# A change to a kernel

A Trainium2 kernel in raw Bass. Each change is traced through the code before it is run; then its result is given, and at the end why.

## The inputs

From the reference program:

~~~python
D_MODEL = 1024
BATCH = 1
SEQ = 1024
DEPTH = 1
D_CONV = D_MODEL
CONV_A_WIDTH = 31
D_RNN = 1536
N_RNN_HEADS = 16
RNN_HEAD_DIM = D_RNN // N_RNN_HEADS
CONV_B_WIDTH = 4
LRU_C = 8.0
D_FF = 4 * D_MODEL
EPS = 1e-6
SPLITS = (D_CONV, D_CONV, D_RNN, D_RNN, D_MODEL, D_MODEL)
D_IN = sum(SPLITS)
CHUNK = 64
GROUP_W = 512
N_GROUPS = 3
D_MIX = N_GROUPS * GROUP_W
H_A = 4
DH_A = GROUP_W // H_A
CONV_K = 4
POOL_WINDOWS = (2, 4, 8, 16)
N_POOL = len(POOL_WINDOWS)
DC_B = GROUP_W // N_POOL
H_C = 4
DH_C = GROUP_W // H_C
N_MEM = 256
_SIZES = (2 * GROUP_W, GROUP_W, GROUP_W, GROUP_W, 2 * H_A, GROUP_W, GROUP_W, GROUP_W, GROUP_W)
N_IN = sum(_SIZES)
_OFFS = tuple(int(v) for v in np.cumsum(_SIZES)[:-1])
_drawn_inputs = setup_inputs
def setup_inputs(seed=0):
    out = dict(first_inputs(seed))
    for name, value in second_inputs(seed + 1).items():
        if name != "x":
            out[name + "_2"] = value
    return out
def setup_inputs(seed=0):
    import zlib
    import numpy as np
    out = dict(_drawn_inputs(seed))
    spreads = {}
    factors = {'g_mix': 4.681,
     'conv_a_b': 3.622,
     'ln_g': 16.255,
     'ln_b': 26.858,
     'b_rg_a': 8.0,
     'b_rg_x': 8.0,
     'g_mlp': 3.041,
     'conv_b_2': 40.015,
     'mem_norm_g_2': 8.0,
     'mlstm_norm_g_2': 4.378,
     'pool_scale_2': 4.824}
    for name, (base, spread) in spreads.items():
        noise = np.random.default_rng([zlib.crc32(name.encode()), seed]).standard_normal(out[name].shape)
        drawn = base * np.exp(spread * noise) if base else spread * noise
        out[name] = __import__('jax').numpy.asarray(drawn.astype(out[name].dtype))
    for name, factor in factors.items():
        out[name] = (out[name] * factor).astype(out[name].dtype)
    return out
~~~

## The kernel

This version passes the check below. Parts that the changes do not touch are left out, as marked.

~~~python
import concourse.bass as bass
from concourse import mybir
from contextlib import ExitStack
F32 = mybir.dt.float32
F32R = mybir.dt.float32r
ALU = mybir.AluOpType
ACT = mybir.ActivationFunctionType
P = 128
HALF = 512
KB = 1024
SEQ = 1024
D = 1024
D_RNN = 1536
HEADS, HEAD = 16, 96
TAPS_A, TAPS_B = 31, 4
# ... lines 16 to 21 left out
TAPS_C = 4
# ... lines 23 to 25 left out
DT = D // P
# ... lines 27 to 36 left out
ROWS = sum(n for _, n in PARAMS)
assert ROWS == 4 * P
NG, GT = D_RNN // (3 * P), 3
NR = D_RNN // P
# ... lines 41 to 43 left out
NP, PAIR = NT // 2, 2 * P
PAD_A, PAD_B, PAD_C, PAD_U = TAPS_A - 1, TAPS_B - 1, TAPS_C - 1, 16
SCALE = float(HD) ** -0.5
class Points:
# ... lines 48 to 60 left out
    def at(self, *point):
        if self.rehearsing and point not in self.known:
            return next(iter(self.sems.values())), 0
        sem, value = self.known[point]
        return self.sems[sem], value
    def now(self, sem, back=0):
        return self.sems[sem], self.count[sem] - back
# ... lines 68 to 70 left out
    def wait_ge(self, sem, value):
        if self.past.get(id(sem), 0) < value:
            self.engine.wait_ge(sem, value)
            self.past[id(sem)] = value
# ... lines 75 to 83 left out
        before, self.names[i] = self.names[i], name
        return i, before
def build_program(nc, A, out):
    ctx = ExitStack()
    with ctx:
# ... lines 89 to 96 left out
        def sb(name, where, offset, shape, dt=F32):
            n = 4
            for s in shape[1:]:
                n *= s
            assert region[where] + offset + n <= ends[where], name
            return nc.alloc_sbuf_tensor_at(name, shape, dt, offset=region[where] + offset)
# ... lines 103 to 105 left out
        cut = lambda half: slice(half * HALF, (half + 1) * HALF)
        par = sb("par", "const", 0, [P, ROWS])
# ... lines 108 to 113 left out
        small = sb("small", "const", 4896, [P, 192])
# ... lines 115 to 122 left out
        offsets, row = {}, 0
# ... lines 124 to 126 left out
        C = lambda name, j: par[:, offsets[name] + j:offsets[name] + j + 1]
        CH = lambda name, j: parh[:, offsets[name] + j:offsets[name] + j + 1]
# ... lines 129 to 136 left out
        blocks, number = [], {}
# ... lines 138 to 146 left out
        EARLY, STAGED = 2, 5
        MIX = [("ya", 0), ("ya", 1), ("ya", 2), ("sa", 5), ("ya", 3), ("sa", 6), ("ya", 4), ("sa", 7), ("ya", 5), ("ya", 6), ("ya", 7)]
        FIRST = [("xb", 0, 0), ("gb", 0, 0), ("gb", 0, 1)]
        for kind, g, t in FIRST + [("xb", 0, 1), ("xb", 0, 2)]:
# ... lines 151 to 170 left out
        for kind, j in [("sa", j) for j in range(STAGED)] + MIX:
# ... lines 172 to 215 left out
        def weight_views(k):
            _, kt, cols = blocks[k]
            n = kt * cols
            return (whi[k % 3][:, 0:n].rearrange("p (k c) -> p k c", k=kt),
# ... lines 220 to 226 stand in the diff
        yb = [sb(f"yb{j}", "y", 4096 * j, [P, SEQ]) for j in range(DT)]
        o = 0
        xb_in = sb("xb_in", "g", o, [P, SEQ + 32]); o += 4 * (SEQ + 32)
        v = [sb(f"v{t}", "g", o + 4096 * t, [P, SEQ]) for t in range(GT)]; o += 4096 * GT
# ... lines 231 to 234 left out
        nsp8 = small[:, 144:144 + NR]
        def gate_pieces(g, n):
            w = (A["w_rg_a"][0], A["w_rg_x"][0])[n]
            for a, c in PAIRS:
                for q in range(4):
                    r0, r1 = max(q * HEAD, a * P), min((q + 1) * HEAD, (a + 1) * P)
                    c0, c1 = max(q * HEAD, c * P), min((q + 1) * HEAD, (c + 1) * P)
                    if r0 < r1 and c0 < c1:
# ... lines 243 to 256 stand in the diff
        xcols = [sb(f"xcols{n}", "g", 64 * KB + 2048 * n, [P, HALF]) for n in range(2)]
        squares = [sb(f"squares{n}", "g", 68 * KB + 2048 * n, [P, HALF]) for n in range(2)]
        h2 = pair("h2", "g", 0, DT)
        factor = sb("factor", "g", 64 * KB, [P, SEQ])
        tmp = [sb(f"tmp{n}", "g", 68 * KB + 2048 * n, [P, HALF]) for n in range(2)]
        ff = pair("ff", "h", 0, DT)
        GG, GF2 = small[:, 64:72], gcol[:, :].rearrange("p (j n) -> p j n", n=2)
        g_final, norm_g = (par[:, offsets[n]:offsets[n] + DT] for n in ("g_final", "norm_g_2"))
        mem_in = sb("mem_in", "g", 24 * KB, [P, NM, D])
        mem_sq = sb("mem_sq", "g", 32 * KB, [P, D])
        mn = pair("mn", "g", 8 * KB, DT, N_MEM)
        km = sb("km", "g", 0, [P, NH, N_MEM])
        vm = sb("vm", "g", 4 * KB, [P, NM, GROUP])
        sqm = [sb(f"sqm{n}", "g", 36 * KB + 4096 * n, [P, SEQ]) for n in range(2)]
        square_sum = [sb(f"square_sum{n}", "g", 44 * KB + 4096 * n, [P, SEQ]) for n in range(2)]
        tmp2 = [sb(f"tmp_2_{n}", "g", 72 * KB + 2048 * n, [P, HALF]) for n in range(4)]
        h3 = pair("h3", "h", 0, DT)
        y1 = x1
        row = [sb(f"row{n}", "g", (8 + 17 + 8) * KB + 4096 * n, [P, SEQ]) for n in range(5)]
        R = lambda n: row[n][0:NH, :]
        chunks = lambda n: row[n][0:NH, :].rearrange("p (c t) -> p c t", t=P)
        bias = small[:, 80:82]
        mm4, mp4 = small[0:NH, 84:92], small[0:NH, 92:100]
# ... lines 280 to 282 left out
        uw = [sb(f"uw{n}", "g", 8 * KB + 4224 * n, [P, PAD_U + SEQ]) for n in range(3)]
        zb = sb("zb", "g", 8 * KB + 4224 * 3, [P, SEQ])
        yp = pair("yp", "g", 25 * KB, NH)
        qc = sb("qc", "g", 8 * KB, [P, SEQ])
        zc = sb("zc", "g", 12 * KB, [P, SEQ])
        pr = [sb(f"pr{n}", "g", 16 * KB + 2048 * n, [P, 2, N_MEM]) for n in range(NT // 2)]
# ... lines 289 to 295 left out
        both = lambda p: slice(p * PAIR, (p + 1) * PAIR)
# ... lines 297 to 327 left out
        points = Points({n: ctx.enter_context(nc.semaphore(n)) for n in signals}
                        | {f"{n}_landed": ctx.enter_context(nc.semaphore(f"{n}_landed")) for n in landings})
        up, at, now = points.up, points.at, points.now
        place = {}
        def sync(sp):
            w = Once(sp)
            loaded = [0]
            def landed(name, *point):
                return up(f"{name}_landed", *point, by=16)
            def ahead(k):
                while loaded[0] <= min(k + 1, last_block):
                    i = loaded[0]
                    loaded[0] += 1
                    pieces, kt, cols = blocks[i]
                    view = raw[i % 2][:, 0:kt * cols].rearrange("p (k c) -> p k c", k=kt)
                    if i >= 2:
                        w.wait_ge(*at("w", i - 2))
                    if i == number["gates"]:
                        w.wait_ge(*at("cleared"))
                    for n, ((c0, c1), src) in enumerate(pieces):
                        point = [("raw", i)] if n == len(pieces) - 1 else []
                        sp.dma_start(view[:, :, c0:c1], src).then_inc(*landed(f"raw{i % 2}", *point))
            def load_x(half, j):
                sp.dma_start(x_in[:, j:j + 2, cut(half)], x_t[:, j:j + 2, cut(half)]).then_inc(*landed(f"x{half}_{j}", ("x_in", j, half)))
            def load_gates(g):
                for n in range(2):
# ... lines 354 to 357 left out
                    for m, (dst, src) in enumerate(pieces):
                        point = [("gate_w", g, n)] if m == len(pieces) - 1 else []
                        sp.dma_start(dst, src).then_inc(*landed(f"gate{n}", *point))
            for j in range(0, DT, 2):
                load_x(0, j)
            sp.dma_start(ident[:], A["ident"]).then_inc(*landed("ident", ("ident",)))
            sp.dma_start(par[:], A["par"]).then_inc(*landed("par", ("par_in",)))
            ahead(0)
            for j in range(0, DT, 2):
                load_x(1, j)
# ... lines 368 to 376 stand in the diff
                    spill(2 * g - 2)
                    spill(2 * g - 1)
                ahead(number["yb", g, 3] + 1)
            w.wait_ge(*at(f"vg{NG - 1}_lo", GT - 1, 1))
            w.wait_ge(*at("gate", NG - 1, GT - 1, 1, 1))
            for j in range(KEPT):
                w.wait_ge(*at("spilled", j))
                sp.dma_start(uc[j][:], uc_dram[j]).then_inc(*landed(f"uc{j}", ("reloaded", j)))
            ahead(number["ya", DT - 1] + 3)
            for j in range(DT):
                ahead(number["wo", j] + 2)
                for half in range(2):
                    if j:
                        w.wait_ge(*at("x1", j - 1, half))
                    else:
                        w.wait_ge(*at("un_lo", DT - 1, 1))
                        w.wait_ge(*at("mixed", DT - 1, 1))
                    sp.dma_start(xcols[half][:], x_t[:, j, cut(half)]).then_inc(
                        *landed(f"xc{half}", ("xcols", j, half)))
            ahead(number["w1", FC - 1, DT - 1] + 2)
            w.wait_ge(*at("w1", FC - 1, DT - 1, 1))
            sp.dma_start(mem_in[:], A["mem_2"][0].rearrange("(t p) d -> p t d", p=P)).then_inc(*landed("mem", ("mem_in",)))
            ahead(number["kv", 2 * NH - 1] + 2)
            sp.dma_start(bias[0:NH, 0:1], A["b_gates_2"][:, 0:NH].rearrange("l n -> n l")).then_inc(*landed("bias"))
            sp.dma_start(bias[32:32 + NH, 0:1], A["b_gates_2"][:, NH:2 * NH].rearrange("l n -> n l")).then_inc(
                *landed("bias", ("bias",)))
            ahead(number["gates"] + 2)
            w.wait_ge(*at("m_row"))
            sp.dma_start(rows_dram[0], R(1)).then_inc(*landed("row_out"))
            w.wait_ge(*at("nb_row"))
            sp.dma_start(rows_dram[1], R(4)).then_inc(*landed("row_out"))
            sp.dma_start(mp_dram, mp4).then_inc(*landed("row_out", ("rows_out",)))
            w.wait_ge(*at("rows_out"))
            sp.dma_start(mprev[:].rearrange("p (h c) -> p h c", h=NH), mp_dram.partition_broadcast(P)).then_inc(
                *landed("mp", ("mprev",)))
            sp.dma_start(rcnt[:], A["rcnt"]).then_inc(*landed("rcnt", ("rcnt",)))
            for g in range(NH):
                ahead(number["za", g] + 2)
                w.wait_ge(*at("za_gate", g, 1))
                sp.dma_start(sz_dram[g], work[g % 2][:, 0:SEQ]).then_inc(*landed(f"sz_out{g % 2}", ("sz_out", g)))
            w.wait_ge(*at("za", NH - 1, 1))
            for p in range(NP):
                sp.dma_start(mb[:, :, both(p)], rows_dram[0, :, both(p)].partition_broadcast(P)).then_inc(*landed(f"mb{p}", ("mb", p)))
                sp.dma_start(nb[:, :, both(p)], rows_dram[1, :, both(p)].partition_broadcast(P)).then_inc(*landed(f"nb{p}", ("nb", p)))
            ahead(last_block)
            def gate_load(p):
# ... lines 423 to 425 left out
                sp.dma_start(sz[:, :, both(p)], sz_dram[:, :, both(p)].rearrange("h p t -> p h t")).then_inc(
                    *landed(f"sz_in{p}", ("sz", p)))
            def store(t):
                w.wait_ge(*at("x3", t))
                sp.dma_start(out_rows[:, t, :], x3[t % 2][:]).then_inc(*landed(f"out{t % 2}", ("stored", t)))
            for c in range(NT):
                if c % 2 == 0:
                    gate_load(c // 2)
                if c == 0:
                    sp.dma_start(last_raw[:], w_out2[0:GROUP, 3 * PAIR:4 * PAIR].rearrange("(k p) c -> p k c", p=P)).then_inc(
                        *landed("last", ("last_raw",)))
                    sp.dma_start(grow[:], A["final_norm_g_2"].partition_broadcast(P)).then_inc(*landed("gain", ("gain",)))
# ... lines 438 to 444 left out
        def tensor(pe):
# ... lines 446 to 460 left out
            def block_product(k, name, right, right_name, half, c=0, kt=DT, k0=0, stop=True, used=True):
# ... lines 462 to 464 left out
                cs = slice(c * P, (c + 1) * P)
# ... lines 466 to 488 left out
            def x_sums(half):
                b = bank("x_sums", half)
                w.wait_ge(*at("x_total", DT - 1, half))
                for q in range(4):
                    last = pe.matmul(b[:, q:q + 1], x_total[half][:, q * P:(q + 1) * P], ones[:, 0:1], start=True, stop=True)
                last.then_inc(*up("pe_done", ("x_sum", half)))
            def x_spread(half):
# ... lines 496 to 504 stand in the diff
                        hi, lo = weight_views(k)
                        w.wait_ge(*at("w", k))
                        point = [(*key, half)] + ([("used", k)] if half else []) if n == DT - 1 else None
                        three_products(b[:], (hi[:, n, :], lo[:, n, :]), (h[0][n][:, cut(half)], h[1][n][:, cut(half)]), n == 0, point)
            def gate_tile(g, c):
                rows_ = [a for a, cc in PAIRS if cc == c]
                for n in range(2):
                    w.wait_ge(*at("gate_w", g, n))
                    for half in range(2):
                        b = bank("gate", g, c, n, half)
                        for m, a in enumerate(rows_):
# ... lines 516 to 518 left out
                        last.then_inc(*up("pe_done", ("gate", g, c, n, half)))
            def conv_blocks(j):
                block(("va", j), h, "h")
                block(("ga", j), h, "h")
# ... lines 523 to 531 stand in the diff
            for g in range(NG):
                for t in range(1 if g else 2, GT):
                    block(("gb", g, t), h, "h")
                if g + 1 < NG:
# ... lines 536 to 544 left out
                else:
# ... lines 546 to 550 left out
                    for j in range(EARLY):
                        block(("sb", j), h, "h")
                for c4 in range(4):
                    add_block(("yb", g, c4), vg, f"vg{g}", GT)
            sum_users = ring.names[4:]
            ring.names, ring.turn = ring.names[:4], 0
            def mean_sum(j):
                w.wait_ge(*(at("reloaded", j) if j < KEPT else at("uc", j)))
                for half in range(2):
                    if j == 0:
                        w.wait_ge(*at("free", *sum_users[half]))
                    sum_into(mean_banks[half], j, uc[j][:, cut(half)], ("mean_sum", j, half))
            for j in range(EARLY, DT):
# ... lines 564 to 787 left out
        def scalar(act):
            w = Once(act)
            split = [0]
            def ahead(k):
                while split[0] <= min(k, last_block):
                    i = split[0]
                    split[0] += 1
                    raw_, hi, _ = weight_tiles(i)
                    w.wait_ge(*at("raw", i))
                    if i >= 3:
                        w.wait_ge(*at("used", i - 3))
                    act.activation(hi, raw_, ACT.Copy).then_inc(*up("w_hi_done", ("w_hi", i)))
            def did(*point):
                return up("act_done", *point)
            def bank(*name):
                return banks[place[name]]
            def split_hi(name, hi, source, scale=1.0):
                act.activation(hi, source, ACT.Copy, scale=scale).then_inc(*did(name))
# ... lines 806 to 830 stand in the diff
                for half in halves:
                    w.wait_ge(*at("xb", g, t, half))
                    w.wait_ge(*(at("xb_conv", j - 1) if j else at("xb_pad")))
                    act.activation(xb_in[:, PAD_B + half * HALF:PAD_B + (half + 1) * HALF], bank("xb", g, t, half)[:], ACT.Identity,
                                   bias=C("b_in", Z_XB // P + j)).then_inc(*did(("xb_in", j, half), ("free", "xb", g, t, half)))
                if 1 in halves:
                    ahead(number["xb", g, t] + 3)
            def gb_tile(g, t, halves=(0, 1)):
# ... lines 839 to 848 left out
                w.wait_ge(*now("act_done"))
                if t:
                    w.wait_ge(*(at("gelu", j - 1)))
                elif g:
                    w.wait_ge(*at(f"vg{g - 1}_lo", GT - 1, 1))
                act.activation(T1[:], G[t][:], ACT.Square, scale=2.0 * 0.044715 ** 0.5).then_inc(*did(("G_square", j)))
                w.wait_ge(*at("G_cubic", j))
                act.activation(T1[:], T1[:], ACT.Tanh, scale=2.0 * 0.7978845608028654).then_inc(*did(("G_tanh", j)))
            def gate_tile(g, c):
# ... lines 858 to 876 left out
                    act.activation(bank("gate", g, c, 0, half)[:], T1[:, cut(half)], ACT.Exp, scale=nsp8[:, j:j + 1],
                                   bias=nsp8[:, j:j + 1]).then_inc(*did(("a_square", j, half)))
                w.wait_ge(*now("act_done"))
# ... lines 880 to 897 stand in the diff
                    act.activation(b[:], b[:], ACT.Tanh, bias=CH("b_in", Z_GA // P + j), scale=0.5).then_inc(*did(("ga_tanh", j, half)))
                ahead(number["ga", j] + 3)
            def sb_tile(j):
# ... lines 901 to 905 left out
            def sa_tile(j):
                for half in range(2):
                    w.wait_ge(*at("sa", j, half))
                    w.wait_ge(*(at("mixed", j - STAGED, half) if j >= STAGED else at("uc", DT - 1)))
                    w.wait_ge(*at("yb", NG - 1, 3, 1, 1))
                    act.activation(sa[j][:, cut(half)], bank("sa", j, half)[:], ACT.Tanh, bias=CH("b_in", Z_SA // P + j),
                                   scale=0.5).then_inc(*did(("sa_tanh", j, half), ("free", "sa", j, half)))
                ahead(number["sa", j] + 3)
            w.wait_ge(*at("par"))
# ... lines 915 to 923 left out
            w.wait_ge(*at("lam_min"))
            act.activation(small[:, 32:32 + NR], small[:, 16:16 + NR], ACT.Exp).then_inc(*did(("lam_exp",)))
            for g in range(NG):
# ... lines 927 to 947 stand in the diff
                    ahead(number["yb", g, c4] + 3)
            for j in range(EARLY, DT):
                sb_tile(j)
            for j in range(DT):
                for half in range(2):
                    at_sq = 2 * j + half
                    w.wait_ge(*at("centred", j, half))
                    w.wait_ge(*(at("var_sum", (at_sq - 4) // 2, half) if at_sq >= 4 else at("yb", NG - 1, 3, 1, 1)))
                    act.activation(sq[at_sq % 4][:], uc[j][:, cut(half)], ACT.Square).then_inc(*did(("sq", j, half)))
# ... lines 957 to 962 left out
            for half in range(2):
                for j in range(DT + 1):
                    if j < DT:
# ... lines 966 to 968 left out
                        elif half:
                            w.wait_ge(*at("silu", DT - 2 + j, 0))
                        act.activation(mean_banks[j % 2][:], uc[j][:, cut(half)], ACT.Tanh, bias=CH("ln_b", j), scale=0.5).then_inc(
                            *did(("z_tanh", j, half)))
                        w.wait_ge(*now("act_done"))
                        act.activation(uc[j][:, cut(half)], uc[j][:, cut(half)], ACT.Identity, bias=CH("ln_b", j), scale=0.5).then_inc(
                            *did(("z_half", j, half)))
                    if j:
                        w.wait_ge(*at("silu", j - 1, half))
                        split_hi(("un_hi", j - 1, half), un[0][j - 1][:, cut(half)], uc[j - 1][:, cut(half)])
                    if (half, j) in SA_AT_SILU:
                        sa_tile(2 + SA_AT_SILU.index((half, j)))
            def split_mix(j):
                w.wait_ge(*at("mixed", j, 1))
                w.wait_ge(*at("sa", DT - 1, 1))
# ... lines 984 to 996 left out
            for j in range(DT):
                ahead(number["wo", j] + 2)
                for half in range(2):
# ... lines 1000 to 1002 left out
                    if j:
                        w.wait_ge(*(at("square_total", j - 1, half) if j > 1 else at("mixed", DT - 1, 1)))
                        act.activation(squares[half][:], x1[j][:, cut(half)], ACT.Square).then_inc(*did(("squares", j, half)))
                    else:
                        w.wait_ge(*at("var", half))
                        act.activation(sum_banks[half][:], x1[j][:, cut(half)], ACT.Square).then_inc(*did(("squares", j, half)))
            def stat_square(j):
                w.wait_ge(*at("x2", j, 1))
                w.wait_ge(*(at("square_sums", j - 2) if j >= 2 else at("w1", FC - 1, DT - 1, 1)))
                to = sqm[j % 2] if j else square_sum[0]
                act.activation(to[:], x1[j][:], ACT.Square).then_inc(*did(("sqm", j)))
            for f in range(FC):
                for j in range(DT):
# ... lines 1016 to 1020 left out
                    for half in range(2):
                        t = tmp[half]
                        w.wait_ge(*at("relu", f, j, half))
                        act.activation(t[:], t[:], ACT.Square).then_inc(*did(("relu_square", f, j, half)))
                        w.wait_ge(*now("act_done"))
                        w.wait_ge(*(at("w2", f - 1, DT - 1, 1) if f else at("wo", DT - 1, 1)))
                        split_hi(("ff_hi", f, j, half), ff[0][j][:, cut(half)], t[:])
                for j in range(DT):
# ... lines 1029 to 1031 left out
                    if f == FC - 1 and j in (1, 2):
                        w.wait_ge(*at("mem_in"))
                        w.wait_ge(*now("act_done"))
                        act.activation(mem_sq[:], mem_in[:, j - 1, :], ACT.Square, accum_out=stat[:, 15 + j:16 + j]).then_inc(
# ... lines 1036 to 1071 left out
            w.wait_ge(*now("act_done"))
# ... lines 1073 to 1075 left out
            w.wait_ge(*now("act_done"))
            act.activation(R(3), R(3), ACT.Ln, bias=1.0).then_inc(*did(("f_ln",)))
            for g in range(NH):
                ahead(number["u", g] + 2)
                for half in range(2):
                    w.wait_ge(*at("u", g, half))
                    w.wait_ge(*(at("pooled_lo", g - 1) if g else at("u_clear")))
                    act.activation(uw[0][:, PAD_U + half * HALF:PAD_U + (half + 1) * HALF], bank("u", g, half)[:], ACT.Copy).then_inc(
# ... lines 1084 to 1102 left out
            for g in range(NH):
# ... lines 1104 to 1109 left out
                for tp in range(NT // 2):
                    scores = bank("scores", g, tp)[:].rearrange("p (q m) -> p q m", q=2)
                    top, total = small[:, 100 + 4 * tp:102 + 4 * tp], small[:, 102 + 4 * tp:104 + 4 * tp]
# ... lines 1113 to 1115 left out
                    act.activation(pr[tp][:, 0, :], scores[:, 0, :], ACT.Exp, bias=top[:, 0:1], scale=SCALE,
                                   accum_out=total[:, 0:1]).then_inc(*did(("exp", g, tp, 0)))
                    act.activation(pr[tp][:, 1, :], scores[:, 1, :], ACT.Exp, bias=top[:, 1:2], scale=SCALE,
                                   accum_out=total[:, 1:2]).then_inc(*did(("exp", g, tp, 1), ("free", "scores", g, tp)))
# ... lines 1120 to 1136 left out
            for j in range(2 * NH):
                to = (q_all if j < NH else k_all)[:, j % NH, :]
                ahead(number["qk", j] + 2)
                for half in range(2):
                    w.wait_ge(*at("qk", j, half))
                    w.wait_ge(*(at("qk_conv", j - 1) if j else at("qk_pad")))
                    act.activation(work[0][:, PAD_C + half * HALF:PAD_C + (half + 1) * HALF], bank("qk", j, half)[:], ACT.Copy).then_inc(
# ... lines 1144 to 1146 left out
                act.activation(work[1][:, PAD_C:PAD_C + SEQ], to, ACT.Tanh).then_inc(*did(("qk_tanh", j)))
# ... lines 1148 to 1202 left out
            def back(c):
# ... lines 1204 to 1211 left out
                act.activation(sqs[:], o_all[:, :, tok], ACT.Square).then_inc(*did(("sqs", c)))
# ... lines 1213 to 1216 left out
                act.activation(dens[:], dens[:], ACT.Square, scale=2.0 * EPS ** 0.5).then_inc(*did(("dens", c)))
# ... lines 1218 to 1227 left out
            def multiply_out(t):
                for m in range(2):
# ... lines 1230 to 1232 left out
                    act.activation(x3[t % 2][:, m * HALF:(m + 1) * HALF], b[:], ACT.Copy).then_inc(*did(("x3_copy", t, m)))
                    w.wait_ge(*now("act_done"))
                    act.activation(b[:], b[:], ACT.Square, accum_out=part[:, t, m:m + 1]).then_inc(
# ... lines 1236 to 1264 left out
        def vector(dve):
            w = Once(dve)
            split = [0]
            def ahead(k):
                while split[0] <= min(k, last_block):
                    i = split[0]
                    split[0] += 1
                    raw_, hi, lo = weight_tiles(i)
                    w.wait_ge(*at("w_hi", i))
                    if i >= 3:
                        w.wait_ge(*at("used", i - 3))
                    dve.tensor_tensor(lo, raw_, hi.bitcast(F32), ALU.subtract).then_inc(*up("w_lo_done", ("w", i)))
            def did(*point):
                return up("dve_done", *point)
            def own():
                w.wait_ge(*now("dve_done"))
            def bank(*name):
                return banks[place[name]]
            def split_lo(name, lo, value, hi, *more):
                dve.tensor_tensor(lo, value, hi.bitcast(F32), ALU.subtract).then_inc(*did(name, *more))
            def scaled_lo(name, lo, value, scale, hi, *more):
                dve.scalar_tensor_tensor(lo, value, scale, hi.bitcast(F32), ALU.mult, ALU.subtract).then_inc(*did(name, *more))
# ... lines 1287 to 1294 left out
            def x_totals(half):
                total = x_total[half]
                for j in range(1, DT):
# ... lines 1298 to 1304 stand in the diff
                w.wait_ge(*at("x_sum", half))
                dve.tensor_scalar(stat[:, columns], bank("x_sums", half)[:, 0:4], 1.0 / D, EPS, ALU.mult, ALU.add).then_inc(
                    *did((f"x{half}_mean",), ("free", "x_sums", half)))
                inverse(columns, f"x{half}")
            def h_tiles(half, follow=()):
                b = bank("x_scale", half)
                w.wait_ge(*at("x_scale", half))
                for j in range(DT + 1):
                    if j < DT:
                        if half or j >= 4:
                            w.wait_ge(*(at("h_lo", j - 4, half) if j >= 4 else at("h_lo", j + 4, 0)))
                        dve.scalar_tensor_tensor(x_z[j % 4][:], x_in[:, j, cut(half)], C("g_mix", j), b[:], ALU.mult, ALU.mult).then_inc(
                            *did(("x_z", j, half), *([("free", "x_scale", half)] if j == DT - 1 else [])))
# ... lines 1318 to 1334 stand in the diff
            def xb_tile(g, t):
                j = g * GT + t
                ahead(number["xb", g, t] + 3)
                w.wait_ge(*at("xb_in", j, 1))
                if g:
                    w.wait_ge(*at("gate", g - 1, 1 if t == 0 else 2, 1, 1))
                for m in range(TAPS_B):
                    weight, source = C("conv_b_w", m * NR + j), xb_in[:, m:m + SEQ]
                    own()
                    if m == 0:
                        dve.tensor_scalar(v[t][:], source, weight, C("conv_b_b", j), ALU.mult, ALU.add).then_inc(*did())
                    else:
                        point = [("rnn_in", g, t), ("xb_conv", j)] if m == TAPS_B - 1 else []
                        dve.scalar_tensor_tensor(v[t][:], source, weight, v[t][:], ALU.mult, ALU.add).then_inc(*did(*point))
# ... lines 1349 to 1356 left out
            def gate_tile(g, c):
# ... lines 1358 to 1368 left out
                own()
                dve.tensor_tensor(T3[:], T1[:], T3[:], ALU.mult).then_inc(*did())
                own()
# ... lines 1372 to 1395 stand in the diff
                    for c in range(2):
                        for half in range(2):
                            j = c4 * 2 + c
                            to, b = yb[j][:, cut(half)], bank("yb", g, c4, c, half)
                            w.wait_ge(*at("yb", g, c4, c, half))
                            points_ = [("yb_sum", g, j, half), ("free", "yb", g, c4, c, half)]
                            if g == 0:
                                dve.tensor_copy(to, b[:]).then_inc(*did(*points_))
                            else:
# ... lines 1405 to 1418 stand in the diff
                    dve.scalar_tensor_tensor(to, bank("ga", j, half)[:], 1.0, to, ALU.add, ALU.mult).then_inc(
                        *did(("conv_in", j, half), ("free", "ga", j, half)))
                ahead(number["ga", j] + 3)
                started[0] = j + 1
            def mix_gate(j):
                for half in range(2):
                    w.wait_ge(*at("sb_tanh", j, half))
                    w.wait_ge(*at("yb_sum", NG - 1, j, half))
                    dve.scalar_tensor_tensor(yb[j][:, cut(half)], bank("sb", j, half)[:], 1.0, yb[j][:, cut(half)], ALU.add,
                                             ALU.mult).then_inc(*did(("m", j, half), ("free", "sb", j, half)))
# ... lines 1429 to 1433 left out
            lam = par[:, offsets["lam"]:offsets["lam"] + NR]
            la, lb, lc, ld = (small[:, 16 * n:16 * n + NR] for n in range(4))
# ... lines 1436 to 1455 left out
            own()
            dve.scalar_tensor_tensor(la, ld, 2.0, la, ALU.mult, ALU.add).then_inc(*did())
            own()
# ... lines 1459 to 1464 stand in the diff
                    taps(4)
                if g + 1 < NG:
                    taps(8)
                    conv_input(2 * g)
# ... lines 1469 to 1477 left out
                    conv_input(2 * g + 1)
# ... lines 1479 to 1485 left out
                else:
# ... lines 1487 to 1489 left out
                    conv_input(2 * g)
# ... lines 1491 to 1493 left out
                    conv_input(2 * g + 1)
                    for j in range(EARLY):
# ... lines 1496 to 1535 left out
            def mix(j, half):
# ... lines 1537 to 1539 left out
                dve.scalar_tensor_tensor(sa[j][:, cut(half)], sa[j][:, cut(half)], 1.0, b[:], ALU.add, ALU.mult).then_inc(
                    *did(("free", "ya", j, half)))
                own()
                dve.tensor_tensor(yb[j][:, cut(half)], yb[j][:, cut(half)], sa[j][:, cut(half)], ALU.add).then_inc(
# ... lines 1544 to 1562 left out
            for j in range(DT):
                ahead(number["wo", j] + 2)
                for half in range(2):
# ... lines 1566 to 1571 left out
                    if j:
                        total = sum_banks[half] if j < DT - 1 else squares[half]
                        w.wait_ge(*at("squares", j, half))
                        dve.tensor_tensor(total[:], sum_banks[half][:], squares[half][:], ALU.add).then_inc(*did(("square_total", j, half)))
# ... lines 1576 to 1645 left out
            for c in range(2 * NH):
                if c == 1:
# ... lines 1648 to 1654 left out
                    dve.tensor_tensor(small[:, 72:80], stat[:, 0:8], stat[:, 0:8], ALU.mult).then_inc(*did())
                    own()
                    dve.tensor_tensor(stat[:, 8:16], stat[:, 8:16], small[:, 72:80], ALU.mult).then_inc(*did())
# ... lines 1658 to 1675 left out
            dve.scalar_tensor_tensor(R(2), R(2), 0.0, R(3), ALU.min, ALU.subtract).then_inc(*did())
# ... lines 1677 to 1682 left out
            dve.tensor_tensor(R(0), R(0), R(3), ALU.subtract).then_inc(*did(("x_row",)))
# ... lines 1684 to 1696 left out
            dve.scalar_tensor_tensor(R(4), R(3), -1.0, R(1), ALU.mult, ALU.subtract).then_inc(*did(("nb_row",)))
            def silu2(to, scratch, b, points_):
                dve.scalar_tensor_tensor(to, scratch, 1.0, b, ALU.add, ALU.mult).then_inc(*did(*points_))
            def add_blocks(key, before):
                for c4 in range(4):
                    ahead(number[key, c4] + 2)
                    for c in range(2):
                        for half in range(2):
                            j, b = c4 * 2 + c, bank(key, c4, c, half)
                            w.wait_ge(*at(key, c4, c, half))
# ... lines 1707 to 1712 left out
            for g, window in enumerate(WINDOWS):
# ... lines 1714 to 1731 left out
                dve.scalar_tensor_tensor(uw[src][:, PAD_U:], uw[src][:, PAD_U:], 1.0 / window, uw[0][:, PAD_U:], ALU.mult,
                                         ALU.subtract).then_inc(*did(("pooled", g)))
# ... lines 1734 to 1753 left out
            for g in range(NH):
                ahead(number["qc", g] + 2)
                for tp in range(NT // 2):
                    scores = bank("scores", g, tp)[:].rearrange("p (q m) -> p q m", q=2)
                    top, total = small[:, 100 + 4 * tp:102 + 4 * tp], small[:, 102 + 4 * tp:104 + 4 * tp]
# ... lines 1759 to 1765 left out
                    dve.reciprocal(total, total).then_inc(*did())
                    own()
                    for q in range(2):
                        dve.tensor_scalar(pr[tp][:, q, :], pr[tp][:, q, :], total[:, q:q + 1], None, ALU.mult).then_inc(
# ... lines 1770 to 1789 left out
            for j in range(2 * NH):
                to = (q_all if j < NH else k_all)[:, j % NH, :]
                ahead(number["qk", j] + 2)
                w.wait_ge(*at("qk_copy", j, 1))
                for m in range(TAPS_C):
                    weight, source = CH("conv_w_2", m * 2 * NH + j), work[0][:, m:m + SEQ]
                    if m == 0:
                        dve.tensor_scalar(to, source, weight, CH("conv_b_2", j), ALU.mult, ALU.add).then_inc(*did())
                    else:
                        own()
                        dve.scalar_tensor_tensor(to, source, weight, to, ALU.mult, ALU.add).then_inc(
                            *did(*([("qk_conv", j)] if m == TAPS_C - 1 else [])))
                w.wait_ge(*at("qk_tanh", j))
                dve.scalar_tensor_tensor(to, work[1][:, PAD_C:PAD_C + SEQ], 1.0, to, ALU.add, ALU.mult).then_inc(*did(("qk_silu", j)))
                if j >= NH:
                    own()
                    dve.tensor_scalar(to, to, SCALE, None, ALU.mult).then_inc(*did(("k_scaled", j)))
# ... lines 1807 to 1824 left out
            def front(c):
# ... lines 1826 to 1828 left out
                if c % 2 == 0:
                    cs, ends_ = slice(c, c + 2), mb[:, :, c * P + P - 1:(c + 2) * P:P]
                    dve.tensor_tensor(w_view[:, :, cs], xc_view[:, :, cs], ends_, ALU.subtract).then_inc(*did(("w_arg", p)))
                    w.wait_ge(*at("mprev"))
                    dve.tensor_tensor(a_view[:, :, cs], mp_view[:, :, cs], ends_, ALU.subtract).then_inc(*did(("a_arg", p)))
# ... lines 1834 to 1970 left out
~~~

## The check

Each version is built for the chip and then run in the instruction-level simulator with its race detector on. The run must end, and the outputs must be finite and agree with the reference within bounds. A version can fail by a data race, a semaphore race, a deadlock, NaN or inf, wrong values, a read of memory that it has not written, or a refusal by the build. The simulator fills memory that was never written with NaN and refuses most reads of bytes that still belong to an earlier tile.

## Change 1, to the kernel above

~~~diff
--- before.py
+++ after.py
@@ -220,7 +220,7 @@
                     wlo[k % 3][:, 0:n].rearrange("p (k c) -> p k c", k=kt))
         x_t = A["x_t"].rearrange("(j p) t -> p j t", p=P)
         x_in = sb("x_in", "y", 0, [P, DT, SEQ])
-        x_sq = [sb(f"x_sq{n}", "g", 48 * KB + 2048 * n, [P, HALF]) for n in range(4)]
+        x_sq = [sb(f"x_sq{n}", "g", (48 if n < 4 else 60) * KB + 2048 * n, [P, HALF]) for n in range(DT)]
         x_z = [sb(f"x_z{n}", "g", 56 * KB + 2048 * n, [P, HALF]) for n in range(4)]
         x_total = [sb(f"x_total{half}", "g", 64 * KB + 2048 * half, [P, HALF]) for half in range(2)]
         h = pair("h", "h", 0, DT)
@@ -243,14 +243,20 @@
                         yield (gate_w[n][r0 - a * P:r1 - a * P, PAIRS.index((a, c)), c0 - c * P:c1 - c * P],
                                w[4 * g + q, r0 - q * HEAD:r1 - q * HEAD, c0 - q * HEAD:c1 - q * HEAD])
         KEPT = DT - 2
-        acc = [sb(f"acc{n}", "g", o + 4096 * n, [P, SEQ]) for n in range(2)]; o += 2 * 4096
-        u_in = [sb(f"u_in{n}", "g", o + 4224 * n, [P, PAD_A + SEQ + 2]) for n in range(2)]
+        NE, NO = (TAPS_A + 1) // 2, TAPS_A // 2
+        evens = sb("evens", "g", o, [P, HALF + 4])
+        odds = sb("odds", "g", o + 2080, [P, HALF])
+        both_ = sb("both", "g", o + 2080 + 2048, [P, HALF])
+        pairs_ = sb("pairs", "g", o + 2080 + 4096, [P, HALF + NE])
+        tap_sums = small[:, 0:NO * DT].rearrange("p (i j) -> p i j", j=DT)
+        conv_at = o + 8288
+        u_in = [sb(f"u_in{n}", "g", conv_at + 4224 * n, [P, PAD_A + SEQ + 2]) for n in range(2)]
         uc_dram = nc.dram_tensor("uc_dram", (KEPT, P, SEQ), F32).ap()
-        uc = [sb(f"uc{j}", "g", 4096 * j, [P, SEQ]) for j in range(KEPT)] + acc
+        uc = [sb(f"uc{j}", "g", 4096 * j, [P, SEQ]) for j in range(KEPT)] + [u[:, 0:SEQ] for u in u_in]
         un = ([sb(f"un_hi{j}", "g", 32 * KB + 4096 * j, [P, SEQ], F32R) for j in range(DT)],
-              [sb(f"un_lo{j}", "g", 4096 * j if j < KEPT else o - 4096 * (DT - j), [P, SEQ], F32R) for j in range(DT)])
+              [sb(f"un_lo{j}", "g", 4096 * j if j < KEPT else conv_at + 4224 * (j - KEPT), [P, SEQ], F32R) for j in range(DT)])
         sq = [sb(f"sq{n}", "g", 32 * KB + 2048 * n, [P, HALF]) for n in range(4)]
-        sa_buf = [sb(f"sa{n}", "g", at_, [P, SEQ]) for n, at_ in enumerate((24 * KB, 28 * KB, 64 * KB, o, o + 4224))]
+        sa_buf = [sb(f"sa{n}", "g", at_, [P, SEQ]) for n, at_ in enumerate((24 * KB, 28 * KB, 64 * KB, o, o + 4096))]
         sa = [sa_buf[j % STAGED] for j in range(DT)]
         mx = pair("mx", "h", 0, DT)
         x1 = [sb(f"x1_{j}", "y", 4096 * j, [P, SEQ]) for j in range(DT)]
@@ -368,9 +374,9 @@
             sp.dma_start(mask[:], A["mask"]).then_inc(*landed("mask", ("mask",)))
             ahead(number["xb", 0, 2] + 3)
             def spill(j):
-                ahead(number["va", j + 2] + 4)
+                ahead(number["va", j + 2] + 1)
                 w.wait_ge(*at("uc", j))
-                sp.dma_start(uc_dram[j], acc[j % 2][:]).then_inc(*landed(f"spill{j % 2}", ("spilled", j)))
+                sp.dma_start(uc_dram[j], u_in[j % 2][:, 0:SEQ]).then_inc(*landed(f"spill{j % 2}", ("spilled", j)))
             for g in range(NG):
                 load_gates(g)
                 if g:
@@ -496,9 +502,11 @@
                 w.wait_ge(*at("ident"))
                 w.wait_ge(*at(f"x{half}"))
                 spread(0, half, "x_scale")
-            def blocks_together(keys, half):
+            def blocks_together(keys, half, between=()):
                 together = [bank(*key, half) for key in keys]
                 for n in range(DT):
+                    if n in (2, 4) and between:
+                        between[n // 2 - 1](1)
                     w.wait_ge(*at("h_lo", n, half))
                     for key, b in zip(keys, together):
                         k = number[key]
@@ -523,9 +531,7 @@
             x_sums(0)
             x_spread(0)
             blocks_together(FIRST[:2], 0)
-            blocks_together(FIRST[2:], 0)
-            x_sums(1)
-            x_spread(1)
+            blocks_together(FIRST[2:], 0, (x_sums, x_spread))
             blocks_together(FIRST, 1)
             for t in range(1, GT):
                 block(("xb", 0, t), h, "h")
@@ -806,25 +812,25 @@
             def root(columns, name):
                 w.wait_ge(*at(f"{name}_mean"))
                 act.activation(stat[:, columns], stat[:, columns], ACT.Sqrt).then_inc(*did((f"{name}_root",)))
-            def x_squares(half):
-                for j in range(DT):
-                    w.wait_ge(*at("x_in", j // 2 * 2, half))
-                    if half or j >= 4:
-                        w.wait_ge(*(at("x_total", max(j - 4, 1), half) if j >= 4 else at("x_total", j + 4, 0)))
-                    act.activation(x_sq[j % 4][:], x_in[:, j, cut(half)], ACT.Square).then_inc(*did(("x_square", j, half)))
+            def x_square(j, half):
+                w.wait_ge(*at("x_in", j // 2 * 2, half))
+                if half:
+                    w.wait_ge(*at("x_total", max(j, 1), 0))
+                act.activation(x_sq[j][:], x_in[:, j, cut(half)], ACT.Square).then_inc(*did(("x_square", j, half)))
             def h_tiles(half):
                 for j in range(DT):
                     w.wait_ge(*at("x_z", j, half))
                     split_hi(("h_hi", j, half), h[0][j][:, cut(half)], x_z[j % 4][:])
+                    if half == 0:
+                        x_square(j, 1)
             w.wait_ge(*at("ones"))
             act.activation(small[:, 0:8], ones[:], ACT.Sqrt).then_inc(*did(("table",)))
-            x_squares(0)
-            ahead(0)
+            for j in range(DT):
+                x_square(j, 0)
+            ahead(1)
             root(slice(0, 4), "x0")
-            ahead(1)
             h_tiles(0)
             ahead(2)
-            x_squares(1)
             root(slice(4, 8), "x1")
             def xb_tile(g, t, halves=(0, 1)):
                 j = g * GT + t
@@ -880,18 +886,21 @@
                 act.activation(T1[:], T1[:], ACT.Tanh, scale=sp4[:, j:j + 1], bias=sp4[:, j:j + 1]).then_inc(*did(("a_tanh", j)))
                 w.wait_ge(*at("free", "gate", g, c, 0, 1))
                 act.activation(T1[:], T1[:], ACT.Sqrt, scale=0.25).then_inc(*did(("keep", j)))
+                if c == 2:
+                    conv_values(2 * g + 1)
                 w.wait_ge(*at("lru", j))
                 if g:
                     w.wait_ge(*at("yb", g - 1, 3, 1, 1))
                 split_hi((f"vg{g}_hi", c), vg[0][c][:], T1[:])
-            def conv_input(j):
+            def conv_values(j):
                 n = j % 2
                 for half in range(2):
                     w.wait_ge(*at("va", j, half))
-                    w.wait_ge(*(at("u_pad") if j < 2 else at("uc", j - 2)))
+                    w.wait_ge(*(at("u_pad") if j < 2 else at("spilled", j - 2)))
                     act.activation(u_in[n][:, PAD_A + half * HALF:PAD_A + (half + 1) * HALF], bank("va", j, half)[:], ACT.Identity,
                                    bias=CH("b_in", Z_VA // P + j), scale=0.5).then_inc(*did(("va_half", j, half), ("free", "va", j, half)))
                 ahead(number["va", j] + 3)
+            def conv_gates(j):
                 for half in range(2):
                     b = bank("ga", j, half)
                     w.wait_ge(*at("ga", j, half))
@@ -927,21 +936,23 @@
                 for t in range(1 if g else 2, GT):
                     gb_tile(g, t)
                 if g + 1 < NG:
-                    conv_input(2 * g)
+                    conv_values(2 * g)
+                    conv_gates(2 * g)
                     gate_tile(g, 0)
                     gate_tile(g, 1)
                     xb_tile(g + 1, 0)
                     gate_tile(g, 2)
-                    conv_input(2 * g + 1)
+                    conv_gates(2 * g + 1)
                     xb_tile(g + 1, 1)
                     xb_tile(g + 1, 2)
                     gb_tile(g + 1, 0)
                 else:
                     gate_tile(g, 0)
                     gate_tile(g, 1)
-                    conv_input(2 * g)
+                    conv_values(2 * g)
+                    conv_gates(2 * g)
                     gate_tile(g, 2)
-                    conv_input(2 * g + 1)
+                    conv_gates(2 * g + 1)
                     for j in range(EARLY):
                         sb_tile(j)
                 for c4 in range(4):
@@ -1298,7 +1309,7 @@
                     w.wait_ge(*at("x_square", j, half))
                     if j > 1:
                         own()
-                    dve.tensor_tensor(total[:], x_sq[0][:] if j == 1 else total[:], x_sq[j % 4][:], ALU.add).then_inc(
+                    dve.tensor_tensor(total[:], x_sq[0][:] if j == 1 else total[:], x_sq[j][:], ALU.add).then_inc(
                         *did(("x_total", j, half)))
             def x_factors(half):
                 columns = slice(half * 4, half * 4 + 4)
@@ -1318,17 +1329,18 @@
                     if j:
                         w.wait_ge(*at("h_hi", j - 1, half))
                         split_lo(("h_lo", j - 1, half), h[1][j - 1][:, cut(half)], x_z[(j - 1) % 4][:], h[0][j - 1][:, cut(half)])
+            x_totals(0)
+            ahead(0)
+            x_factors(0)
+            ahead(1)
             w.wait_ge(*at("par_in"))
             dve.tensor_scalar(parh[:], par[:], 0.5, None, ALU.mult).then_inc(*did(("par",)))
-            x_totals(0)
-            x_factors(0)
-            ahead(0)
-            ahead(1)
             h_tiles(0)
             ahead(2)
             x_totals(1)
             dve.memset(xb_in[:, 0:PAD_B], 0.0).then_inc(*did(("xb_pad",)))
             for n in range(2):
+                dve.memset(u_in[n][:, PAD_A + SEQ:], 0.0).then_inc(*did())
                 dve.memset(u_in[n][:, 0:PAD_A], 0.0).then_inc(*did(*([("u_pad",)] if n else [])))
             x_factors(1)
             h_tiles(1)
@@ -1372,24 +1384,52 @@
                 dve.tensor_tensor_scan(T1[:], T2[:], T3[:], 0.0, ALU.mult, ALU.add).then_inc(*did(("scan", j)))
                 own()
                 dve.tensor_tensor(T1[:], T1[:], G[c][:], ALU.mult).then_inc(*did(("lru", j), ("gated", g, c)))
+                if c == 2:
+                    ahead(number["va", 2 * g + 1] + 3)
                 taps(2)
                 w.wait_ge(*at(f"vg{g}_hi", c))
                 split_lo((f"vg{g}_lo", c, 0), vg[1][c][:], T1[:], vg[0][c][:], (f"vg{g}_lo", c, 1))
             tap = [0, 0]
             started = [0]
+            LAST = 3 * NE
             def taps(n):
-                while n and tap[0] < started[0]:
-                    j, m = tap
-                    to, weight, source = uc[j] if j >= KEPT else acc[j % 2], C("conv_a_w", m * DT + j), u_in[j % 2][:, m:m + SEQ]
-                    own()
-                    if m == 0:
-                        if j >= 2:
-                            w.wait_ge(*at("spilled", j - 2))
-                        dve.tensor_scalar(to[:], source, weight, C("conv_a_b", j), ALU.mult, ALU.add).then_inc(*did())
-                    else:
-                        dve.scalar_tensor_tensor(to[:], source, weight, to[:], ALU.mult, ALU.add).then_inc(
-                            *did(*([("uc", j)] if m == TAPS_A - 1 else [])))
-                    tap[:] = (j, m + 1) if m + 1 < TAPS_A else (j + 1, 0)
+                n *= 1.75
+                while n > 0 and tap[0] < started[0]:
+                    j, s = tap
+                    u, out_, i, kind = u_in[j % 2], u_in[j % 2][:, 0:SEQ], (s - 1) // 3, (s - 1) % 3
+                    weight = lambda m: C("conv_a_w", m * DT + j)
+                    w.wait_ge(*now("dve_done", 0 if s in (0, 1, LAST + 1, LAST + 3) else 1))
+                    if s == 0:
+                        dve.tensor_tensor(pairs_[:, 0:HALF + NE - 1], u[:, 1:2 * (HALF + NE - 1):2], u[:, 2:2 * (HALF + NE - 1) + 1:2],
+                                          ALU.add).then_inc(*did())
+                    elif s > LAST:
+                        if s == LAST + 1:
+                            dve.scalar_tensor_tensor(out_[:, 0::2], evens[:, 0:HALF], C("conv_a_b", j), odds[:], ALU.add, ALU.add).then_inc(
+                                *did())
+                        elif s == LAST + 2:
+                            dve.tensor_tensor(both_[:], both_[:], evens[:, 1:HALF + 1], ALU.subtract).then_inc(*did())
+                        else:
+                            dve.tensor_tensor(out_[:, 1::2], both_[:], odds[:], ALU.subtract).then_inc(*did(("uc", j)))
+                    elif kind == 0:
+                        source = u[:, 2 * i:2 * (HALF + i) + 1:2]
+                        if i == 0:
+                            dve.tensor_scalar(evens[:, 0:HALF + 1], source, weight(0), None, ALU.mult).then_inc(*did())
+                        else:
+                            dve.scalar_tensor_tensor(evens[:, 0:HALF + 1], source, weight(2 * i), evens[:, 0:HALF + 1], ALU.mult,
+                                                     ALU.add).then_inc(*did())
+                    elif kind == 1 and i < NO:
+                        source = u[:, 2 * i + 1:2 * (HALF + i):2]
+                        if i == 0:
+                            dve.tensor_scalar(odds[:], source, weight(1), None, ALU.mult).then_inc(*did())
+                        else:
+                            dve.scalar_tensor_tensor(odds[:], source, weight(2 * i + 1), odds[:], ALU.mult, ALU.add).then_inc(*did())
+                    elif kind == 2:
+                        source, total = pairs_[:, i:HALF + i], tap_sums[:, i, j:j + 1] if i < NO else weight(2 * i)
+                        if i == 0:
+                            dve.tensor_scalar(both_[:], source, total, C("conv_a_b", j), ALU.mult, ALU.add).then_inc(*did())
+                        else:
+                            dve.scalar_tensor_tensor(both_[:], source, total, both_[:], ALU.mult, ALU.add).then_inc(*did())
+                    tap[:] = (j, s + 1) if s < LAST + 3 else (j + 1, 0)
                     n -= 1
             def yb_blocks(g):
                 for c4 in range(4):
@@ -1405,14 +1445,17 @@
                                 w.wait_ge(*at("yb_sum", g - 1, j, half))
                                 dve.tensor_tensor(to, to, b[:], ALU.add).then_inc(*did(*points_))
                             taps(0 if not c4 and (g == NG - 1 or not half) else 1)
+                        if g == NG - 1 and c4 == 0:
+                            mix_gate(c)
                     ahead(number["yb", g, c4] + 3)
-                    if g == NG - 1 and c4 == 0:
-                        for j in range(EARLY):
-                            mix_gate(j)
             def conv_input(j):
                 while tap[0] <= j - 2:
                     taps(1)
                 ahead(number["va", j] + 3)
+                if j >= 2:
+                    w.wait_ge(*at("spilled", j - 2))
+                    for edge in (slice(0, PAD_A), slice(PAD_A + SEQ, PAD_A + SEQ + 2)):
+                        dve.memset(u_in[j % 2][:, edge], 0.0).then_inc(*did())
                 for half in range(2):
                     to = u_in[j % 2][:, PAD_A + half * HALF:PAD_A + (half + 1) * HALF]
                     w.wait_ge(*at("ga_tanh", j, half))
@@ -1459,6 +1502,9 @@
             dve.tensor_scalar(sp4[:, 0:NR], la, LRU_C / 2, None, ALU.mult).then_inc(*did())
             dve.tensor_scalar(nsp4[:, 0:NR], la, -LRU_C / 2, None, ALU.mult).then_inc(*did())
             dve.tensor_scalar(nsp8, la, -LRU_C, None, ALU.mult).then_inc(*did(("decay",)))
+            own()
+            tap_pairs = par[:, offsets["conv_a_w"]:offsets["conv_a_w"] + 2 * NO * DT].rearrange("p (i k j) -> p i k j", k=2, j=DT)
+            dve.tensor_tensor(tap_sums, tap_pairs[:, :, 0, :], tap_pairs[:, :, 1, :], ALU.add).then_inc(*did())
             for g in range(NG):
                 for t in range(1 if g else 2, GT):
                     gb_tile(g, t)
~~~

### Trace

1. Hunks in order.
   - `x_sq` grows from 4 to DT=8 slots, the new ones at 68 to 76 KB of region g.
   - `acc` goes. `evens`, `odds`, `both_`, `pairs_` and `tap_sums` arrive, `u_in` moves to `conv_at`, and `uc[6..7]`, `un_lo[6..7]` and two `sa_buf` slots follow.
   - `spill` loads fewer blocks first and stores from `u_in`.
   - PE folds `x_sums(1)` and `x_spread(1)` into the third early block.
   - ACT interleaves the half-1 squares with `h_tiles(0)` and splits `conv_input` into `conv_values` and `conv_gates`.
   - DVE reorders its start, clears the `u_in` tails, replaces the 31 taps by 52 steps, moves `mix_gate`, clears edges again and computes `tap_sums`.

2. Layout.
   - `evens` is 516·4=2064 B at o, `odds` o+2080..4128, `both_` o+4128..6176, `pairs_` 528·4=2112 B to o+8288=`conv_at`. None overlap.
   - `u_in` ends at o+16736, against o+16640 before: 96 B growth. The region's end is left out, so no total can be formed.
   - `sa_buf` at o and o+4096 ends at o+8192, clear of `conv_at`. Its first write waits `at("uc", DT - 1)`, after the last read of `both_` and `odds`.
   - `un_lo[6]` starts where `uc[6]` does, so the in-place split keeps its shape.

3. Can the new `x_sq` slots collide with the early pad memsets in `u_in`? The old `un_lo[6]` sat at o while `un_hi` held 32 to 64 KB and `sa_buf[2]` held 64 to 68 KB, and these are live together. That puts o at 68 KB or higher and `conv_at` above 76 KB, past `x_sq[7]`. `x_z` (56 to 64 KB) and `x_total` (64 to 68 KB) are clear too.

4. Half-1 squares. `x_square(j,1)` waits `at("x_total", max(j, 1), 0)`, the reader of `x_sq[j]`; slot 0 is read by total 1, hence the max. The half-0 totals precede `h_tiles(0)` on DVE, so no cycle arises.
   - ACT `ahead(1)` needs raw 0 and 1, and the queue's `ahead(0)` loads both before the half-1 inputs. DVE `ahead(0)` needs only `w_hi` 0, issued before the root.
   - `par_in` is now waited on after `x_factors(0)`, but still before `h_tiles(0)` reads `g_mix`.

5. PE interleave. The order of `bank(...)` calls stays gb(0,1) half 0, x_sums 1, x_scale 1. At n=2 PE waits for the half-1 totals, which DVE makes after all of `h_tiles(0)`. That needs `h_hi`/`h_lo` of half 0 and `w` 2, none of them from the stalled block. The open group and the inserted products sit in different banks.

6. Does the two-phase filter compute the same sum?
   - `evens[s]` = Σ w[2i]u[2(s+i)] over 16 taps and 513 outputs; `odds[s]` takes 15 odd taps.
   - out[2s] = evens[s]+odds[s]+bias.
   - `both_` sums (w[2i]+w[2i+1])·(u[2(s+i)+1]+u[2(s+i)+2]), with w[30] alone for i=15. Less evens[s+1] and odds[s], this leaves exactly out[2s+1].
   - Slices: u[1:1054:2] and u[2:1055:2] both hold 527 items; `pairs_` reads reach 526. Evens at i=15 read up to 1054, inside width 1056. Column 1054 is the tail that `u_in[n][:, PAD_A + SEQ:]` clears, so no NaN enters.

7. Waits between steps, LAST=48. Each accumulator is touched every third step, so `now("dve_done", 1)` covers it.
   - The odd case is s=47 (kind 1, i=15), which issues nothing. s=48 rereads `both_` from s=45 with only s=46 allowed in flight, so it is covered.
   - s=49 waits for all, then overwrites `u` columns that no step reads again. s=50 updates `both_`, complete by s=49's full wait; s=51 waits for s=50.
   - The next j's s=0 waits for all. s=3 reads `pairs_` from s=0, completed by s=1's full wait.

8. `tap_sums` covers `small[:, 0:120]`; `nsp8` starts at 144. It overwrites `la` after an `own()`, and ACT's `lam_exp` use is earlier. The declarations of `sp4` and `nsp4` are left out. The gap between `par` and `small` (2048 to 4896 B) can hold them, but this is not shown. The view "(i k j)" of 240 columns gives i=15, and `tap_sums[:, i, j:j+1]` is a [P,1] scalar. All operands are SBUF tensors on DVE, legal for it.

9. Reuse of `u_in`. ACT `conv_values(j)` waits `at("spilled", j - 2)`; the spill waits `uc`, set at s=51. The DVE edge memsets wait for the same spill and touch columns that ACT does not write. s=0 then waits for them, and the product waits `ga_tanh`, later than `va_half` on ACT. Ordered.

10. Can the earlier stall deadlock? `spill(j)` first loads through va(j+2)+2, because `ahead(k)` loads k+1.
    - By ACT's visible order, va(2g) follows gb(g,2), whose look-ahead of 3 would end at va(2g)+2. xb(g+1,0) precedes va(2g+1), and its +3 ends at va(2g+1)+2. Both fit.
    - Even j: `conv_input(2g)` forces `while tap[0] <= j - 2` before any wait on ACT's later work. This closes for uc(2g-2).

11. Odd j is tighter. ACT's `conv_values(2g + 1)` inside gate tile 2 waits for spilled(2g-1). DVE's `ahead(number["va", 2 * g + 1] + 3)` in the same tile needs a block loaded only after that spill. So uc(2g-1) must already be issued; the forced loop for it comes later, in `conv_input(2g+1)`.
    - Supply: a taps(1) gives 2 steps, taps(2) 4, taps(4) 7, taps(8) 14. The yb blocks of an earlier group give 28, two gb tiles 14, taps(8) 14, gate tiles 4 each, plus lines left out around the xb and gate tiles.
    - Need: at most 104 steps from `conv_input(2g-1)`. The printed part gives about 64, and the rest lies in the left-out lines. The 1.75 factor exceeds 52/31=1.68, so each filter ends no later in the schedule than before. No cycle is shown.

12. `mix_gate(c)` now follows both halves of yb_sum(3,c), and its own waits name them. `uc[6]` as an access pattern still takes `[:, cut(half)]`.

13. Weighing: the arithmetic, scratch reuse and start-up order all close on printed lines. The riskiest new access is ACT's early write into `u_in`, closed against a race by `at("spilled", j - 2)`. Its price is the step-11 dependence on tap supply, a possible hang that the visible lines do not establish. The forecast is a pass, with deadlock as the main alternative.

Verdict before the run: it passes the check (chance of passing: 73 in 100).

### Result

The version passed the check. It also gave the right result on a Trainium2 chip.

## Why change 1 passed

A near version read memory that it had not written, or went out of bounds:

~~~text
RuntimeError: Attempt to read data for sbuf tensor u_in0_134 (id: 91) accessed memory that's partially uninitialized
~~~

From that version to this one:

~~~diff
--- before.py
+++ after.py
@@ -1341,4 +1341,5 @@
             dve.memset(xb_in[:, 0:PAD_B], 0.0).then_inc(*did(("xb_pad",)))
             for n in range(2):
+                dve.memset(u_in[n][:, PAD_A + SEQ:], 0.0).then_inc(*did())
                 dve.memset(u_in[n][:, 0:PAD_A], 0.0).then_inc(*did(*([("u_pad",)] if n else [])))
             x_factors(1)
~~~

The most exposed place is the right edge of `u_in`. The old filter read `u_in[j % 2][:, m:m + SEQ]`, so its furthest column was 30+1023=1053, the last one the product fills. The new steps go one further. The second operand of step 0, `u[:, 2:2 * (HALF + NE - 1) + 1:2]`, is `2:1055:2` and ends at 1054. The last even tap, `u[:, 2 * i:2 * (HALF + i) + 1:2]` with i=15, ends there too. The tile has 1056 columns, so this is in bounds, but nothing else writes 1054 before the first filter.

`dve.memset(u_in[n][:, PAD_A + SEQ:], 0.0)` writes columns 1054 and 1055. It is the only line the near version lacks, and that run refused a read of `u_in0` as "partially uninitialized". The message does not name the reader; likely it is step 0 of filter 0, the first to reach 1054. Step 0 waits `now("dve_done", 0)`, so the memset has finished.

In exact arithmetic the tail cancels: w[30]·u[1054] enters `both_` at its last output and leaves with `evens[512]`. The column still has to be written and finite. The rule comes from the check's statement on unwritten memory and from the message. Later filters clear both edges again after `spilled`.

The trace in hindsight. The forecast was right, and step 6 decided it: it found column 1054 and the line that clears it. The last step ranked the `spilled` wait as riskier, but no run shown broke there.

Step 11 is false in part. "The printed part gives about 64" counts `taps(8)`, which stands under `if g + 1 < NG:`. With NG=4, in the last group the printed supply is 28+14+4+4=50. Step 10 has the same gap: the last group has no xb(g+1,0), and there ACT's printed order puts ga(2g) before va(2g+1).

The pass settles the doubt of step 11 about a hang, the room for `sp4` and `nsp4` in step 8, and the region's end in step 2. Steps 2, 8, 10 and 11 leaned on left-out lines, and step 3 inferred `o` from which old buffers were likely live together.

To carry over. When a filter is rewritten over strided pairs of its input, work out the last index of each new slice and find the write that fills it before the first read, even where that column cancels in the sum.
